# A change to a kernel

A Trainium2 kernel in raw Bass. Each change is traced through the code before it is run; then its result is given, and at the end why.

## The inputs

From the reference program:

~~~python
D_MODEL = 1024
BATCH = 1
SEQ = 512
DEPTH = 2
DEC_BATCH = 8
DEC_SEQ = 1
PAST_LEN = 2048
PAGE_SIZE = 128
HEAD_DIM = 64
N_HEADS_A = D_MODEL // 256
N_HEADS_B = D_MODEL // 256
N_HEADS_C = D_MODEL // 256
DK_B = 128
DV_B = 128
DIL_PATTERNS = ((128, 1), (512, 4), (2048, 16))
WIN_MAX = 2048
ROPE_THETA = 10000.0
CONV_K = 4
DELTA_CHUNK = 64
SB_BLOCK = 128
SB_QK_SCALE = 0.3
PEER_HEADS = 8
PEER_KEYS = 128
PEER_TOPK = 16
PEER_KEY_DIM = 128
PEER_EXPERTS = PEER_KEYS * PEER_KEYS
PEER_BLOCK = 128
RMS_EPS = 1e-6
A_W = N_HEADS_A * HEAD_DIM
B_QK = N_HEADS_B * DK_B
B_V = N_HEADS_B * DV_B
C_W = N_HEADS_C * HEAD_DIM
CONV_CH = 2 * B_QK + B_V
IN_SPLITS = (A_W, A_W, A_W, B_QK, B_QK, B_V, B_V, N_HEADS_B, N_HEADS_B, C_W, C_W, C_W)
N_IN = 3 * A_W + 2 * B_QK + 2 * B_V + 2 * N_HEADS_B + 3 * C_W
kernel_name = 'hybrid_dilated_delta_stickbreak_peer_step'
~~~

The reference program's inputs, by name, type and shape:

~~~text
x_prompt: float32 [1, 512, 1024]
x_sample: float32 [8, 1, 1024]
cache_win_k: float32 [2, 8, 2048, 4, 64]
cache_win_v: float32 [2, 8, 2048, 4, 64]
cache_sb_k: float32 [2, 160, 128, 4, 64]
cache_sb_v: float32 [2, 160, 128, 4, 64]
state_conv: float32 [2, 8, 3, 1536]
state_delta: float32 [2, 8, 4, 128, 128]
page_table: int32 [8, 16]
c_prompt: float32 [1, 1024]
c_sample: float32 [8, 1024]
w_ada: float32 [2, 1024, 6144]
b_ada: float32 [2, 6144]
norm1_g: float32 [2, 1024]
norm2_g: float32 [2, 1024]
w_in: float32 [2, 1024, 3592]
b_q_c: float32 [2, 256]
b_k_c: float32 [2, 256]
qnorm_a: float32 [2, 64]
knorm_a: float32 [2, 64]
conv_w: float32 [2, 4, 1536]
a_log: float32 [2, 4]
dt_bias: float32 [2, 4]
gnorm_b: float32 [2, 128]
w_out: float32 [2, 1024, 1024]
peer_wq: float32 [2, 1024, 1024]
peer_keys: float32 [2, 8, 2, 128, 64]
peer_u: float32 [2, 16384, 1024]
peer_v: float32 [2, 16384, 1024]
~~~

## The kernel

This version passes the check below. Parts that the changes do not touch are left out, as marked.

~~~python
from contextlib import ExitStack
import numpy as np
import concourse.bass as bass
from concourse import mybir
P = 128
D = 1024
KD = D // P
SEQ = 512
NT = SEQ // P
TILES = NT + 1
NB = 8
DEPTH = 2
# ... lines 13 to 97 left out
    put("row", np.tile(r[:, None], (1, 8)))
# ... lines 99 to 120 left out
        self.sample = rows == NB
        self.n = rows if self.sample else P * self.nt
        self.first = not self.sample and tiles[0] == 0
        self.last = not self.sample and tiles[-1] == NT - 1
# ... lines 125 to 128 left out
        self.rows, self.x, self.sample = rows, x, sample
GR = 12
# ... lines 131 to 140 left out
def build(nc, ins, outs):
    x_prompt, x_sample = ins["x_prompt"], ins["x_sample"]
    with ExitStack() as ctx:
        def sem(name):
            return ctx.enter_context(nc.semaphore(name))
# ... lines 146 to 151 left out
        loaded = sem("loaded")
# ... lines 153 to 158 left out
        gathered = [sem(f"gathered{i}") for i in range(GR)]
        freed_by_dve = sem("freed_by_dve")
        freed_by_pe = sem("freed_by_pe")
# ... lines 162 to 168 stand in the diff
        weights_turned = sem("weights_turned")
        diag_ready = sem("diag_ready")
        flushed = sem("flushed")
# ... lines 172 to 209 left out
        G_ = [AR.room(D) for _ in range(GR)]
# ... lines 211 to 224 left out
        vec, act_, pe_, sp_, pool_ = nc.vector, nc.scalar, nc.tensor, nc.sync, nc.gpsimd
        AR.at = WK
        C9 = AR.room(D)
        with nc.Block() as block:
            @block.sync
            def _(sp):
                sp.dma_start(C9[0:NB, :], ins["c_sample"]).then_inc(loaded, 16)
                sp.dma_start(C9[NB:NB + 1, :], ins["c_prompt"]).then_inc(loaded, 16)
                sp.dma_start(CN, ins["consts"]).then_inc(loaded, 16)
                sp.dma_start(X[:, 0:NT, :], x_prompt[0].rearrange("(t p) d -> p t d", p=P)).then_inc(loaded2, 16)
                sp.dma_start(X[0:NB, NT, :], x_sample.rearrange("b s d -> (b s) d")).then_inc(loaded2, 16)
                sp.dma_start(nc_page_table, ins["page_table"].rearrange("b j -> (b j)").unsqueeze(0)).then_inc(loaded2, 16)
                sp.wait_ge(loaded2, 48).then_inc(loaded2, -48)
            @block.scalar
            def _(act):
                act.wait_ge(loaded, 48).then_inc(loaded, -48)
# ... lines 241 to 253 left out
        def choose(l, r, lists, T, sc, index, gt, to_act, from_act, to_pe=None):
# ... lines 255 to 318 left out
            if to_pe is not None:
                vec.sem_inc(to_pe, 1)
# ... lines 321 to 332 left out
        DELTA_CHUNKS = 6
# ... lines 334 to 498 left out
        def lane(tag, ps):
            loaded = sem("loaded_" + tag)
# ... lines 501 to 521 left out
            pages_ready = sem("pages_ready_" + tag)
            paged = [sem(f"{tag}_paged{i}") for i in range(2 if tag == "sample" else 0)]
            half_landed = [sem(f"{tag}_half_landed{i}") for i in range(4 if tag == "sample" else 0)]
            half_free = [sem(f"{tag}_half_free{i}") for i in range(2 if tag == "sample" else 0)]
# ... lines 526 to 531 stand in the diff
                BA = [AR.room(width, rows=R9) for _ in range(2)]
                NG = [AR.room(width, rows=R9) for _ in range(2)]
                MT = [AR.room(width, rows=R9) for _ in range(2)]
                wa = ins["w_ada"][l].rearrange("(k p) n -> p k n", p=P)
                chunks = (end - begin) // width
                ring = len(W)
                cols = lambda n: slice(begin + n * width, begin + (n + 1) * width)
                gain = lambda n: {1: "norm1_g", 4: "norm2_g"}.get((begin + n * width) // D)
                ticks = chunks + 3
                def sp():
                    for t in range(ticks):
# ... lines 543 to 547 left out
                        for n in (0, 1) if t == 0 else [t + 1]:
                            if n < chunks:
# ... lines 550 to 552 left out
                                sp_.dma_start(BA[n % 2], ins["b_ada"][l][cols(n)].partition_broadcast(R9)).then_inc(k_landed[n % 2], 16)
                                if gain(n):
                                    at = (begin + n * width) % D
                                    sp_.dma_start(NG[n % 2], ins[gain(n)][l][at:at + width].partition_broadcast(R9)).then_inc(k_landed[n % 2], 16)
# ... lines 557 to 577 left out
                def dve():
                    for t in range(ticks):
                        n = t - 1
                        if 0 <= n < chunks:
                            vec.wait_ge(pe2dve, 1).then_inc(pe2dve, -1)
                            vec.sem_inc(w_used, 1)
# ... lines 584 to 589 left out
                            vec.sem_inc(dve_free, 1)
# ... lines 591 to 593 left out
                            vec.sem_inc(dve2sp, 1)
# ... lines 595 to 597 left out
            def norm(u, shift, H, HT, SEG, SQ, SMALL, ahead):
# ... lines 599 to 601 left out
                def sp():
                    sp_.dma_start(SEG[0:r, :], modulation_rows(u.l, u, shift * D, (shift + 2) * D)).then_inc(loaded, 16)
# ... lines 604 to 622 left out
                def dve():
                    for t in range(ticks):
                        i = t - 1
                        if i == 0:
                            vec.wait_ge(act2dve, 1).then_inc(act2dve, -1)
                            vec.wait_ge(loaded, 16).then_inc(loaded, -16)
                        if 0 <= i < nt:
                            h = H[i][0:r, :]
                            vec.scalar_tensor_tensor(h, X[0:r, u.tiles[i], :], RS[:, i:i + 1], SEG[0:r, D:2 * D], ALU.mult, ALU.mult).then_inc(dve_own, 1)
                            vec.wait_ge(dve_own, 1).then_inc(dve_own, -1)
                            vec.tensor_tensor(h, h, SEG[0:r, 0:D], ALU.add).then_inc(dve2pe, 1)
# ... lines 634 to 651 left out
            def project(u, m, s=None):
# ... lines 653 to 662 left out
                tap = {i: f for f, i in feature_at.items()}
# ... lines 664 to 669 left out
                def destinations(g):
# ... lines 671 to 681 left out
                    if kind == "aq":
                        return [(m_.QKA[0:r, i, 0:AW], 0, CW_)]
                    if kind == "ak":
# ... lines 685 to 691 stand in the diff
                            c = groups[t - 1][0] + ring
                            sp_.dma_start(*w_in_tile(u.l, m.W, c)).then_inc(w_landed[c % ring], 16)
                        if spill and t - 2 in of_samples:
# ... lines 695 to 700 left out
                        yield
                def pe():
                    for t in range(ticks):
# ... lines 704 to 710 stand in the diff
                            lo, hi, _ = CHUNKS[c]
                            if begins:
                                pe_.wait_ge(w_landed[c % ring], 16).then_inc(w_landed[c % ring], -16)
                            if t >= BANKS:
                                pe_.wait_ge(act_free, 1).then_inc(act_free, -1)
                            for k in range(KD):
                                if kind == "feature":
                                    off = i * P - (lo - 768)
                                    last = pe_.matmul(ps[t % BANKS][:, 0:wide], m.W[c % ring][:, k, off:off + P], m.HT[:, k, 0:wide],
# ... lines 720 to 730 left out
                def act():
                    for t in range(ticks):
# ... lines 733 to 735 left out
                        if 0 <= g < len(groups):
                            act_.wait_ge(pe2act, 1).then_inc(pe2act, -1)
                            if groups[g][4]:
                                act_.sem_inc(w_used, 1)
# ... lines 740 to 746 left out
                            else:
# ... lines 748 to 757 left out
                                if out_to_dram:
                                    last.then_inc(act_own, 1)
                                    act_.wait_ge(act_own, 1).then_inc(act_own, -1)
                                    act_.sem_inc(act_free, 1)
                                    act_.sem_inc(act2sp, 1)
# ... lines 763 to 767 left out
                        f = tap.get(t - 3)
                        if f is not None:
# ... lines 770 to 772 left out
                def dve():
                    for t in range(ticks):
                        if t == 0:
                            if u.first:
# ... lines 777 to 783 stand in the diff
                        f = tap.get(t - 2)
                        if f is not None:
                            vec.wait_ge(act2dve, 1).then_inc(act2dve, -1)
                            y = T[f % 3]
# ... lines 788 to 853 left out
            def small_loads(u, m):
# ... lines 855 to 858 left out
                sp_.dma_start(m.BC[0:r, 0:AW], ins["b_q_c"][u.l].partition_broadcast(r)).then_inc(loaded2, 16)
                sp_.dma_start(m.BC[0:r, AW:2 * AW], ins["b_k_c"][u.l].partition_broadcast(r)).then_inc(loaded2, 16)
                sp_.dma_start(m.AL[0:r, :], ins["a_log"][u.l].partition_broadcast(r)).then_inc(loaded2, 16)
                sp_.dma_start(m.DT[0:r, :], ins["dt_bias"][u.l].partition_broadcast(r)).then_inc(loaded2, 16)
                sp_.dma_start(m.GN[0:r, :], ins["gnorm_b"][u.l].partition_broadcast(r)).then_inc(loaded2, 16)
            SMALL_LOADS = 13
            def heads(u, m):
# ... lines 866 to 869 left out
                SQ = m.HS[0:r, 0:nt * 512].rearrange("p (t h e) -> p t h e", t=nt, h=8)
# ... lines 871 to 895 left out
                def dve():
                    for t in range(ticks):
                        if t == 0:
# ... lines 899 to 903 left out
                            vec.sem_inc(dve2sp, 1)
                            if not u.sample:
                                vec.sem_inc(dve2pe, 1)
# ... lines 907 to 911 left out
                        if t == 2:
# ... lines 913 to 925 left out
                            vec.sem_inc(dve2sp, 1)
                            if not u.sample:
                                vec.sem_inc(dve2pe, 1)
# ... lines 929 to 976 left out
            def attend_a(u, m):
# ... lines 978 to 1010 left out
                def dve():
                    for t in range(ticks):
# ... lines 1013 to 1020 left out
                        if 0 <= k < len(items):
# ... lines 1022 to 1025 left out
                            vec.sem_inc(dve_free, 1)
# ... lines 1027 to 1233 left out
            def delta_inverse(u, m):
# ... lines 1235 to 1267 left out
                def dve():
                    for t in range(ticks):
                        n = (t - 5) // 2
                        if t >= 5 and t % 2 == 1 and n < len(rounds):
                            v, i = rounds[n]
                            vec.wait_ge(pe2dve, 1).then_inc(pe2dve, -1)
                            if v == 0:
                                vec.tensor_tensor(H4(m.R[:, i, :]), bc(ident, 1, NH), H4(ps[n % 2][:, :]), ALU.subtract)
                                vec.tensor_tensor(H4(m.T[:, i, :]), bc(ident, 1, NH), H4(m.LM[n % 2]), ALU.subtract).then_inc(dve_own, 1)
# ... lines 1277 to 1281 left out
                        if t % 2 == 1 and n < len(rounds):
                            v, i = rounds[n]
                            vec.tensor_tensor(H4(m.LM[n % 2]), H4(m.L[:, i, :]), bc(cst("levels")[:, v * P:(v + 1) * P], 1, NH), ALU.mult).then_inc(dve2pe, 1)
                        yield
                return ticks, {"pe": pe, "dve": dve, "act": act}
            def delta_scan(u, m):
# ... lines 1288 to 1328 left out
                def dve():
                    for t in range(ticks):
                        if t == 0:
                            if u.first:
                                vec.memset(S, 0.0).then_inc(dve2pe, 1)
                            else:
                                vec.sem_inc(dve2pe, 1)
# ... lines 1336 to 1357 left out
            def gated_norm(u, m, ahead):
                r, nt = u.rows, u.nt
                o = m.O[0:r, :, AW:3 * AW]
                SQ = m.NSQ[0:r]
# ... lines 1362 to 1393 left out
            def out_projection(u, m):
# ... lines 1395 to 1400 left out
                def sp():
                    for t in range(ticks):
                        if t == 0:
                            sp_.dma_start(m.GP1[0:r, :], modulation_rows(u.l, u, 2 * D, 3 * D)).then_inc(loaded, 16)
# ... lines 1405 to 1471 left out
            def queries(u, m):
# ... lines 1473 to 1518 left out
                def act():
                    for t in range(ticks):
# ... lines 1521 to 1525 left out
                        if 0 <= h < PH:
                            act_.wait_ge(pe2act, 1).then_inc(pe2act, -1)
                            if h % 2 == 1:
                                act_.sem_inc(w_used, 1)
# ... lines 1530 to 1539 left out
            def queries_sample(u, m):
# ... lines 1541 to 1577 left out
                def act():
                    for t in range(ticks):
# ... lines 1580 to 1583 left out
                        if t == PH + 2:
                            act_.wait_ge(pe2act, 1).then_inc(pe2act, -1)
                            act_.sem_inc(w_used, 4)
# ... lines 1587 to 1595 left out
            def choose_tile(u, m, i=0, apart=False):
                ticks = CHOOSE_YIELDS + 3
                after = CHOOSE_YIELDS + 2
                def dve():
                    if u.sample:
                        steps = choose(u.l, SROWS, 1, PICKS_S, m.SCS, IDI_S, GT_S, dve2act, act2dve)
                    else:
                        steps = choose(u.l, P, PH, PICKS, SC[i], IDI[u.sets + i], GT[u.sets + i], dve2act, act2dve, None if apart else dve2pe)
                    for t in range(ticks):
                        if t != CHOOSE_YIELDS:
                            next(steps, None)
                        if t == after and u.sample:
                            vec.wait_ge(act2dve, 1).then_inc(act2dve, -1)
                            vec.sem_inc(chosen_sample, 1)
                        if t == after and apart:
                            vec.sem_inc(index_ready, 1)
                        if t == after and not u.sample and not apart:
                            vec.wait_ge(pe2dve, 1).then_inc(pe2dve, -1)
                            vec.tensor_copy(u.IDT[i], ps[2][:, 0:P]).then_inc(dve_own, 1)
                            vec.wait_ge(dve_own, 1).then_inc(dve_own, -1)
                            vec.sem_inc(chosen, 1)
                        yield
                def act():
                    gt = GT_S[0:SROWS] if u.sample else GT[u.sets + i]
                    for t in range(ticks):
                        if t == CHOOSE_YIELDS:
                            act_.wait_ge(dve2act, 1).then_inc(dve2act, -1)
                            act_.activation(gt, gt, ACT.Exp).then_inc(act2dve, 1)
                        if t == after and u.sample:
                            act_.wait_ge(pe2act, 1).then_inc(pe2act, -1)
                            act_.copy(H2S[0:SROWS, 0:GBLK], ps[0][0:SROWS, :])
                            act_.copy(H2S[0:SROWS, GBLK:D], ps[1][0:SROWS, :]).then_inc(act2dve, 1)
                        yield
                def pe():
                    for t in range(ticks):
                        if t == 0 and u.sample:
                            for half in range(2):
                                last = pe_.matmul(ps[half][0:SROWS, :], cst("replicate", NB), m.H[0][0:NB, half * GBLK:(half + 1) * GBLK],
                                                  start=True, stop=True)
                            last.then_inc(pe2act, 1)
                        if t == CHOOSE_YIELDS and not u.sample and not apart:
                            pe_.wait_ge(dve2pe, 1).then_inc(dve2pe, -1)
                            pe_.transpose(ps[2][:, 0:P], PICKS.IDX, ident).then_inc(pe2dve, 1)
                        yield
                return ticks, {"dve": dve, "act": act, "pe": pe}
            def turn_index(u, i):
                def pe():
                    pe_.wait_ge(index_ready, 1).then_inc(index_ready, -1)
                    pe_.transpose(ps[2][:, 0:P], PICKS.IDX, ident).then_inc(pe2dve, 1)
                    yield
                    yield
                def dve():
                    yield
                    vec.wait_ge(pe2dve, 1).then_inc(pe2dve, -1)
                    vec.tensor_copy(u.IDT[i], ps[2][:, 0:P]).then_inc(dve_own, 1)
                    vec.wait_ge(dve_own, 1).then_inc(dve_own, -1)
                    vec.sem_inc(chosen, 1)
                    yield
                return 2, {"dve": dve, "pe": pe}
            def pick(b):
                return ident[0:NB, b:b + 1].broadcast_to([NB, P])
            def delta_sample(u, m):
# ... lines 1658 to 1665 left out
                def sp():
                    for t in range(-ahead, ticks):
                        if t == -ahead:
                            sp_.dma_start(m.CWR, ins["conv_w"][l].rearrange("j (c p) -> (j c) p", p=P)).then_inc(loaded, 16)
                            sp_.dma_start(m.ST, ins["state_conv"][l].rearrange("b j c -> (b j) c")).then_inc(loaded, 16)
                            for b in range(0, NB, 2):
                                sp_.dma_start(m.SD[:, b * NH:(b + 2) * NH, :], ins["state_delta"][l, b:b + 2].rearrange("b h k v -> k (b h) v")).then_inc(loaded2, 16)
                            sp_.dma_start(outs["conv_sample"][l, :, 0:2], ins["state_conv"][l, :, 1:3]).then_inc(stored, 16)
# ... lines 1674 to 1701 left out
                def pe():
                    for t in range(-ahead, ticks):
# ... lines 1704 to 1709 left out
                        if t == 1:
                            pe_.wait_ge(loaded, 32).then_inc(loaded, -32)
# ... lines 1712 to 1806 left out
            def windows_sample(u, m):
# ... lines 1808 to 1876 left out
                def act():
                    for t in range(ticks):
                        b = t - 1
                        if 0 <= b < NB:
# ... lines 1881 to 1885 left out
                            act_.sem_inc(act_free, 1)
                            act_.sem_inc(act2dve, 1)
# ... lines 1888 to 1894 left out
                def dve():
                    for t in range(ticks):
# ... lines 1897 to 1903 left out
                        if 0 <= b < NB:
# ... lines 1905 to 1909 left out
                            vec.sem_inc(k_used, 1)
                            vec.sem_inc(dve2act, 1)
# ... lines 1912 to 1929 left out
                        if 0 <= b < NB:
                            vec.wait_ge(pe2dve, 1).then_inc(pe2dve, -1)
                            vec.sem_inc(v_used, 1)
# ... lines 1933 to 1938 left out
            def sticks_sample(u, m):
# ... lines 1940 to 1964 left out
                def sp():
                    for t in range(ticks):
                        if t == 0 and by_pool:
                            sp_.dma_start(m.IDP, ins["page_table"].rearrange("b j -> (b j)").partition_broadcast(P)).then_inc(loaded, 16)
# ... lines 1969 to 2021 left out
                def act():
                    for t in range(ticks):
                        if t < NB // 2:
                            for b in (2 * t, 2 * t + 1):
# ... lines 2026 to 2028 left out
                                act_.sem_inc(act_free, 1)
                                act_.sem_inc(query_ready, 1)
# ... lines 2031 to 2050 left out
                def dve():
                    for t in range(ticks):
                        if t == 0 and by_pool:
                            vec.wait_ge(loaded, 16).then_inc(loaded, -16)
                            vec.tensor_copy(m.PF, m.IDP).then_inc(dve_own, 1)
                            vec.wait_ge(dve_own, 1).then_inc(dve_own, -1)
                            vec.tensor_scalar(m.PF, m.PF, float(P), cst("row")[:, 0:1], ALU.mult, ALU.add).then_inc(dve_own, 1)
# ... lines 2058 to 2060 left out
                        if n >= 0 and n % 2 == 0 and n // 2 < NB:
                            b = n // 2
                            vec.wait_ge(pe2dve, 1).then_inc(pe2dve, -1)
                            vec.sem_inc(half_free[1], 1)
                            vec.tensor_tensor(m.OD[b], ps[b % 2][0:NH, 0:AW], cst("head_diag", NH), ALU.mult).then_inc(dve2pe, 1)
                        if t == keys + 3:
# ... lines 2067 to 2069 left out
                            src, step = m.WS, 1
                            while step < PAGES:
# ... lines 2072 to 2075 left out
                                src, step = dst, 2 * step
# ... lines 2077 to 2082 left out
                        if 0 <= h < keys:
# ... lines 2084 to 2093 left out
                            vec.sem_inc(half_free[half], 1)
                            if h == keys - 1:
                                vec.sem_inc(dve2act, 1)
                        yield
                return ticks, {"sp": sp, "pe": pe, "act": act, "dve": dve, "pool": pool if by_pool else None}
            def rows_back(u, m):
                def sp():
                    for dst, lo, hi in ((m.PZ[0:NB, 0, :], 2304, 2816), (m.BA[0:NB, 0, :], 2816, 2824), (m.QKC[0:NB, 0, :], 2824, 3336),
                                        (m.VC[0:NB, 0, :], 3336, 3592), (m.QKA[0:NB, 0, :], 0, 512), (m.VA[0:NB, 0, :], 512, 768)):
                        sp_.dma_start(dst, ROWS[:, lo:hi]).then_inc(loaded, 16)
                    yield
                    sp_.wait_ge(loaded, 96).then_inc(loaded, -96)
                    yield
                return 2, {"sp": sp}
            def after_lane(it, stages):
                def waits(eng):
                    def program():
                        eng.wait_ge(it.stage_over, 4 * stages)
# ... lines 2112 to 2121 left out
            def walk(stages, number, name, eng):
                for ticks, programs, _ in stages:
# ... lines 2124 to 2134 left out
                    eng.sem_inc(stage_over, 1)
# ... lines 2136 to 2139 left out
            def token_mixers(u, m, s=None):
# ... lines 2141 to 2145 left out
                first_w = lambda: [sp_.dma_start(*w_in_tile(u.l, m.W, c)).then_inc(w_landed[c], 16) for c in range(len(m.W))]
                first_w_out = lambda: [sp_.dma_start(*w_out_tile(u.l, e.W, j)).then_inc(w_landed[j], 16) for j in range(len(e.W))]
                again = norm(u, 3, e.H, e.HT, e.SEG, e.SQJ, e.SMALL, lambda: keys_ahead(u, e))
                if u.sample:
                    delta, windows = paced(delta_sample(u, m), 80), paced(windows_sample(u, m), 80)
                    cached = paced(sticks_sample(u, sticks), 170)
# ... lines 2152 to 2158 stand in the diff
                        paced(delta_inverse(u, m), 64), paced(delta_scan(u, m), 18), paced(gated_norm(u, e, first_w_out), 9),
                        paced(out_projection(u, e), 36), paced(again, 14), paced(queries(u, e), 40),
                        paced(choose_tile(u, e, 0), 59), paced(choose_tile(u, e, 1), 59)]
            it = Room()
            it.modulate, it.token_mixers, it.walk, it.ps, it.walked = modulate, token_mixers, walk, ps, 0
            it.sample_norm, it.rows_back, it.after_lane, it.after_experts, it.stage_over = sample_norm, rows_back, after_lane, after_experts, stage_over
            it.choose_tile, it.turn_index = choose_tile, turn_index
            return it
        tables = [ins[n].rearrange("l e d -> (l e) d") for n in ("peer_u", "peer_v")]
# ... lines 2168 to 2173 left out
        def paced(stage, length):
            ticks, programs = stage
            return ticks, programs, length
        def when(stages, lo, hi):
            whole = sum(length for _, _, length in stages)
            at, times = 0.0, []
            for ticks, _, length in stages:
# ... lines 2181 to 2183 left out
        class Walked:
            owners = []
            by_dve = 0
# ... lines 2187 to 2193 stand in the diff
            batches = [b for phase in phases for which, b, rows, _, _ in phase if which == "v" and rows[0] == 0]
            for phase in phases:
                for which, b, rows, _, _ in phase:
# ... lines 2197 to 2207 left out
            owners = Walked.owners
            for b in batches:
                b.of_dot, b.of_row = {}, {}
            for b in batches:
                first = [rows for phase in phases for which, other, rows, _, _ in phase if which == "u" and other is b][0]
                b.ahead = len(first) % b.n
            for k, b in enumerate(batches):
                b.turn = number + k
                b.AV = AV[b.turn % 2]
# ... lines 2217 to 2223 stand in the diff
                    b.begin_at = step + 1
                if which == "u" and not b.sample and n == b.ahead + FLUSH_AFTER:
                    b.copy_at, b.from_psum = step + COPY_AFTER, n + COPY_AFTER + PSUM_AFTER
                if which == "u":
                    Walked.by_dve += 1
                    owners.append(("dve", Walked.by_dve))
                else:
                    Walked.by_pe += 1
                    owners.append(("pe", Walked.by_pe))
                    b.last_by_pe = Walked.by_pe
                if which == "v" and n == b.n - 1:
                    b.flush_at = step + FLUSH_AFTER
            due = {}
            for step, (which, b, n) in enumerate(walked):
                if which == "v" and n % 4 == 3:
# ... lines 2239 to 2244 stand in the diff
                b.dots_before = 0
                if begins - b.begin_at <= HEAD:
                    b.turn_at = b.begin_at + 1
                elif before == "v" and not other.sample:
                    b.turn_at = begins + FLUSH_AFTER
                else:
                    b.turn_at = begins
                    b.dots_before = owners[other.of_dot[other.n - 1]][1]
# ... lines 2253 to 2260 left out
            def pool():
                for step, (which, b, n) in enumerate(walked):
# ... lines 2263 to 2265 left out
                    if g >= GR:
                        who, count = owners[g - GR]
                        pool_.wait_ge(freed_by_dve if who == "dve" else freed_by_pe, count)
# ... lines 2269 to 2274 left out
            def sp():
                for step in range(steps):
                    which, b, n = at_step(step)
                    if which == "v" and n == 0 and not b.sample and b.part == 0:
                        if b.turn > 1:
                            sp_.wait_ge(added, b.turn)
                        sp_.dma_start(GP, modulation_rows(b.l, Unit(b.l, [0]), 5 * D, 6 * D)).then_inc(gain_loaded, 16)
                    if which == "v" and n == 0 and b.sample:
                        if b.turn > 0:
                            sp_.wait_ge(added, b.turn)
                        sp_.dma_start(ACC[0:NB, :], MODD[b.l][0:NB, 5 * D:6 * D]).then_inc(sample_gain_loaded, 16)
                    for done in batches:
                        if done.l == DEPTH - 1 and not done.sample and step == min(done.flush_at + 2, steps - 1):
                            sp_.wait_ge(added, done.turn + 1)
                            sp_.dma_start(done.y, done.x).then_inc(stored, 16)
                    yield
            def dve():
                gain_here = False
                def flush(b, first):
# ... lines 2294 to 2296 left out
                    else:
                        vec.wait_ge(freed_by_pe, b.last_by_pe)
# ... lines 2299 to 2307 left out
                    vec.sem_inc(flushed, 1)
                    vec.tensor_tensor(b.x, b.x, ACC[0:r, :], ALU.add).then_inc(dve_own, 1)
                    vec.wait_ge(dve_own, 1).then_inc(dve_own, -1)
                    vec.sem_inc(added, 1)
                for step in range(steps):
                    which, b, n = at_step(step)
                    for done in batches:
                        if done.flush_at == step:
                            flush(done, not done.sample and not gain_here)
                            gain_here = gain_here or not done.sample
                    if which == "u":
                        g = b.of_dot[n]
                        vec.wait_ge(gathered[g % GR], landed(g))
                        row = G_[g % GR][0:b.parts, :]
                        if b.hp is not None and n == b.from_psum:
# ... lines 2323 to 2331 stand in the diff
                            w = done.AV[0:done.parts, 0:done.n]
                            vec.tensor_tensor(w, w, done.gate, ALU.mult).then_inc(dve_own, 1)
                            vec.wait_ge(dve_own, 1).then_inc(dve_own, -1)
                            if done.sample:
                                if done.previous is not None:
                                    vec.wait_ge(freed_by_pe, done.previous.last_by_pe)
                                vec.memset(DR, 0.0).then_inc(dve_own, 1)
                                vec.wait_ge(dve_own, 1).then_inc(dve_own, -1)
                                vec.tensor_reduce(SELECT, ident.rearrange("p (j r) -> p r j", j=4)[:, 0:NB, :], AX, ALU.add).then_inc(dve_own, 1)
# ... lines 2341 to 2347 stand in the diff
                for step in range(steps):
                    which, b, n = at_step(step)
                    for done in batches:
                        if not done.sample and done.hp is not None and step == done.copy_at:
                            if not last and done.banks_left > 0:
                                act_.wait_ge(flushed, done.banks_left)
                            if not last and done.dots_left > 0:
                                act_.wait_ge(freed_by_dve, done.dots_left)
                            for i in range(2):
# ... lines 2357 to 2363 stand in the diff
                            act_.wait_ge(weights_turned, 1).then_inc(weights_turned, -1)
                            act_.copy(WT, ps[6][:, 0:P]).then_inc(act_own, 1)
                            act_.wait_ge(act_own, 1).then_inc(act_own, -1)
                            if done.clears:
                                act_.wait_ge(cleared, 1).then_inc(cleared, -1)
                            done.diagonals = 0
                    if which == "v":
# ... lines 2371 to 2373 left out
                        while b.sample and n >= 1 and b.diagonals < min(b.n, n + LEAD + 1):
                            mine = b.diagonals
                            order = owners[b.of_row[mine]][1]
                            if mine >= NDG:
                                act_.wait_ge(freed_by_pe, order - NDG)
                            act_.activation(DG[mine % NDG][0:b.parts, 0:NB], b.mark, ACT.Copy, scale=b.AV[0:b.parts, mine:mine + 1]).then_inc(diag_ready, 1)
                            b.diagonals += 1
                        while not b.sample and step > b.turn_at and b.diagonals < min(QUAD, n // 4 + 2):
                            r = b.diagonals
                            if r >= NDR:
                                act_.wait_ge(freed_by_pe, owners[b.of_row[4 * (r - NDR) + 3]][1])
# ... lines 2385 to 2389 left out
                    for b, r in due.get(step, []):
                        if b.sample and r == b.n // 4 - 1:
                            act_.wait_ge(freed_by_pe, b.last_by_pe)
# ... lines 2393 to 2396 left out
            def pe():
                for step in range(steps):
                    which, b, t = at_step(step)
                    for done in batches:
                        if not done.sample and step == done.turn_at:
                            pe_.wait_ge(gated, 1).then_inc(gated, -1)
                            if done.turn > 0:
                                pe_.wait_ge(flushed, done.turn)
                            if done.dots_before > 0:
                                pe_.wait_ge(freed_by_dve, done.dots_before)
# ... lines 2407 to 2412 stand in the diff
                                pe_.wait_ge(gathered[g % GR], landed(g))
                            for i in range(2):
                                for j in range(4):
# ... lines 2416 to 2418 left out
                                    if i == 1:
                                        last.then_inc(freed_by_pe, 1)
# ... lines 2421 to 2430 left out
                        for i in range(2):
                            for j in range(4):
                                last = pe_.matmul(ps[6 + i][j * QUAD:(j + 1) * QUAD, :], DR[:, r % NDR, j, :],
                                                  G_[b.of_row[4 * r + j] % GR][:, i * GBLK:(i + 1) * GBLK], start=(r == 0), stop=(r == QUAD - 1))
                                if i == 1:
                                    last.then_inc(freed_by_pe, 1)
                    yield
            return steps, {"pool": pool, "sp": sp, "dve": dve, "act": act, "pe": pe}
        def spread(stage, it, stages, lo, hi):
            ticks, programs = stage
            def begun(eng, program):
                def steps():
                    eng.wait_ge(it.stage_over, 4 * stages)
                    yield
                    yield from program()
                return steps
            engines = {"sp": sp_, "pe": pe_, "act": act_, "dve": vec}
            return ([lo + (hi - lo) * (n + 1) / (ticks + 1) for n in range(ticks + 1)],
                    {name: begun(engines[name], program) for name, program in programs.items()})
        def window(of_prompt, of_sample, phases, meanwhile=([], {})):
# ... lines 2451 to 2507 left out
        LP, LS, LM = lane("prompt", ps[0:6]), lane("sample", ps[6:8]), lane("modulation", ps[0:2])
# ... lines 2509 to 2520 left out
        rest_of_samples = [paced(LS.after_lane(LP, LP.walked + 2), 2)] + LS.token_mixers(samples[0], rooms[0])
        block_of([window(LP.token_mixers(units[0], m, own)[:-1],
                         [([paced(LS.sample_norm(samples[0], rooms[0][0], m.HT), 8)], 0.0, 0.022), ([paced(rest, 50)], 0.022, 0.256),
                          (rest_of_samples, 0.264, 1.0)], [], late)])
        expert_windows = []
        for k, u in enumerate(units):
            a, b = (tile_batch(u, i) for i in range(2))
            all_of = lambda which, b, lo=0.0, hi=1.0: (which, b, range(b.n), lo, hi)
# ... lines 2529 to 2535 stand in the diff
                    own = Room()
                    own.u, own.m, own.normed = samples[1], rooms[1][0], None
# ... lines 2538 to 2545 stand in the diff
                LS.ps[:] = ps[0:2]
                of_sample = [paced(LS.after_lane(LP, LP.walked), 1), paced(LS.rows_back(samples[1], rooms[1][0]), 4)] + LS.token_mixers(samples[1], rooms[1])
                expert_windows.append(window([], [(of_sample, 0.0, 0.8)], phases[:-1] + [[all_of("v", b), all_of("u", s, 0.65, 1.0)], [all_of("v", s)]]))
# ... lines 2549 to 2564 left out
def kernel(**inputs):
# ... lines 2566 to 2570 left out
    arrays, ins, outs = {}, {}, {}
    for name in _INS + ["consts"]:
        a = constants() if name == "consts" else _np.ascontiguousarray(inputs[name])
        arrays[f"in_{name}_dram"] = a
        ins[name] = nc.dram_tensor(f"in_{name}_dram", a.shape, _mybir.dt.from_np(a.dtype), kind="ExternalInput").ap()
    for name, shape in _OUTS:
        outs[name] = nc.dram_tensor(f"out_{name}_dram", shape, _mybir.dt.from_np(_np.dtype("float32")), kind="ExternalOutput").ap()
# ... lines 2578 to 2580 left out
~~~

## The check

Each version is built for the chip and then run in the instruction-level simulator with its race detector on. The run must end, and the outputs must be finite and agree with the reference within bounds. A version can fail by a data race, a semaphore race, a deadlock, NaN or inf, wrong values, a read of memory that it has not written, or a refusal by the build. The simulator fills memory that was never written with NaN and refuses most reads of bytes that still belong to an earlier tile.

## Change 1, to the kernel above

~~~diff
--- before.py
+++ after.py
@@ -162,7 +162,6 @@
         chosen = sem("chosen")
         chosen_sample = sem("chosen_sample")
         index_ready = sem("index_ready")
-        dots_done = sem("dots_done")
         cleared = sem("cleared")
         gelu_done = sem("gelu_done")
         gated = sem("gated")
@@ -526,6 +525,7 @@
             weights_ready = sem("weights_ready_" + tag)
             args_ready = sem("args_ready_" + tag)
             query_ready = sem("query_ready_" + tag)
+            taps_landed = sem("taps_landed") if tag == "prompt" else None
             def modulate(l, W, width, begin=0, end=MOD):
                 mark = AR.at
                 R9 = NB + 1
@@ -685,7 +685,6 @@
                         return [(m_.QKA[0:r, i, AW:2 * AW], 0, CW_)]
                     return [((m_.VC if kind == "cv" else m_.VA)[0:r, i, :], 0, CW_)]
                 def sp():
-                    sp_.dma_start(m.CWR, ins["conv_w"][u.l].rearrange("j (c p) -> (j c) p", p=P)).then_inc(loaded, 16)
                     for t in range(ticks):
                         if 0 <= t - 1 < len(groups) and groups[t - 1][4] and groups[t - 1][0] + ring < len(CHUNKS):
                             sp_.wait_ge(w_used, 1).then_inc(w_used, -1)
@@ -704,7 +703,7 @@
                         if t == 0:
                             if s is not None and s.normed is not None:
                                 pe_.wait_ge(*s.normed)
-                            pe_.wait_ge(loaded, 16).then_inc(loaded, -16)
+                            pe_.wait_ge(taps_landed, 16).then_inc(taps_landed, -16)
                             pe_.transpose(ps[4][:, 0:KW * CC], m.CWR, ident[0:KW * CC, 0:KW * CC]).then_inc(pe2dve, 1)
                         if t < len(groups):
                             c, kind, i, begins, ends = groups[t]
@@ -777,7 +776,7 @@
                                 vec.memset(m.BT[:, :, 0:3], 0.0).then_inc(dve2act, 1)
                             else:
                                 vec.tensor_copy(m.BT[:, :, 0:3], TAIL).then_inc(dve2act, 1)
-                        if t == 1:
+                        if t == min(tap) + 2:
                             vec.wait_ge(pe2dve, 1).then_inc(pe2dve, -1)
                             vec.tensor_copy(m.CW, ps[4][:, 0:KW * CC].rearrange("p (j c) -> p j c", j=KW)).then_inc(dve_own, 1)
                             vec.wait_ge(dve_own, 1).then_inc(dve_own, -1)
@@ -2152,7 +2151,8 @@
                     return [paced(heads(u, m), 14)] + ([cached, delta, windows] if u.l == 0 else [delta, windows, cached]) + [
                             paced(gated_norm(u, e, first_w_out), 6), paced(out_projection(u, e), 30), paced(again, 8),
                             paced(queries_sample(u, e), 35), paced(choose_tile(u, e), 20)]
-                begin = norm(u, 0, m.H1, m.HT, m.SEG, m.SQJ, m.SMALL, first_w)
+                taps = lambda: sp_.dma_start(m.CWR, ins["conv_w"][u.l].rearrange("j (c p) -> (j c) p", p=P)).then_inc(taps_landed, 16)
+                begin = norm(u, 0, m.H1, m.HT, m.SEG, m.SQJ, m.SMALL, lambda: (taps(), first_w()))
                 before = [paced(sample_norm(s.u, m, m.HT), 8)] if s is not None and s.normed is None else []
                 return before + [paced(begin, 14), paced(project(u, m, s), 120 if s else 102), paced(unit_lengths(u, m), 31), paced(heads(u, m), 19),
                         paced(attend_a(u, m), 18 + 6 * u.t0), paced(attend_c(u, m), 41 + 20 * u.t0), paced(delta_chunks(u, m), 30),
@@ -2187,7 +2187,7 @@
             by_pe = 0
             batches = 0
         def experts(phases, last=False):
-            walked = []
+            walked, last_stretch = [], last
             for phase in phases:
                 rows = [(lo + (hi - lo) * (n // 4 + 1) / (b.n // 4), i, n, which, b) for i, (which, b, rows, lo, hi) in enumerate(phase) for n in rows]
                 walked += [(which, b, n) for _, _, n, which, b in sorted(rows, key=lambda row: row[:3])]
@@ -2217,7 +2217,7 @@
                 b.sums = ps[4:6] if last and b.sample else ps[6:8]
             for k, b in enumerate(batches):
                 b.previous = batches[k - 1] if k > 0 else None
-                b.clears = not b.sample and k > 0 and b.previous.sample
+                b.clears = not b.sample and (b.previous.sample if k > 0 else b.turn == 0)
             for step, (which, b, n) in enumerate(walked):
                 (b.of_dot if which == "u" else b.of_row)[n] = at + step
                 if which == "u" and n == b.n - 1:
@@ -2239,6 +2239,7 @@
                     due.setdefault(step + LAG, []).append((b, n // 4))
             for b in batches:
                 if b.sample:
+                    b.begin_at = max(b.begin_at, [step for step, row in enumerate(walked) if row == ("v", b, 0)][0] - 1)
                     continue
                 begins = [step for step, row in enumerate(walked) if row == ("v", b, 0)][0]
                 before, other, _ = walked[begins - 1]
@@ -2323,9 +2324,6 @@
                             vec.wait_ge(tokens_in_psum, 1).then_inc(tokens_in_psum, -1)
                         h = b.hp if b.hp is not None and n >= b.from_psum else b.h
                         vec.tensor_tensor_reduce(row, row, h, 1.0, 0.0, ALU.mult, ALU.add, b.AV[0:b.parts, n:n + 1]).then_inc(freed_by_dve, 1)
-                        if n == b.n - 1:
-                            vec.wait_ge(freed_by_dve, owners[g][1])
-                            vec.sem_inc(dots_done, 1)
                     for done in batches:
                         if step == done.begin_at + 1:
                             vec.wait_ge(gelu_done, 1).then_inc(gelu_done, -1)
@@ -2341,7 +2339,8 @@
                                 vec.wait_ge(dve_own, 1).then_inc(dve_own, -1)
                             vec.sem_inc(gated, 1)
                             if not done.sample and done.clears:
-                                vec.wait_ge(freed_by_pe, done.previous.last_by_pe)
+                                if done.previous is not None:
+                                    vec.wait_ge(freed_by_pe, done.previous.last_by_pe)
                                 vec.memset(DR, 0.0).then_inc(cleared, 1)
                     yield
             def act():
@@ -2357,7 +2356,7 @@
                                 i_ = act_.copy(done.hp[:, i * GBLK:(i + 1) * GBLK], done.h[:, i * GBLK:(i + 1) * GBLK])
                             i_.then_inc(tokens_in_psum, 1)
                         if step == done.begin_at:
-                            act_.wait_ge(dots_done, 1).then_inc(dots_done, -1)
+                            act_.wait_ge(freed_by_dve, owners[done.of_dot[done.n - 1]][1])
                             w = done.AV[0:done.parts, 0:done.n]
                             act_.activation(w, w, ACT.Gelu).then_inc(gelu_done, 1)
                         if not done.sample and step == done.turn_at + 1:
@@ -2407,6 +2406,8 @@
                             pe_.transpose(ps[6][:, 0:P], done.AV, ident).then_inc(weights_turned, 1)
                     for b, r in due.get(step, []):
                         if b.sample:
+                            if r == 0 and b.turn > 0 and not last_stretch:
+                                pe_.wait_ge(flushed, b.turn)
                             pe_.wait_ge(diag_ready, 4).then_inc(diag_ready, -4)
                             for j in range(4):
                                 g = b.of_row[4 * r + j]
@@ -2529,7 +2530,7 @@
             phases = [[all_of("u", a)], [("u", b, range(HEAD), 0.0, 1.0)], [all_of("v", a)], [("u", b, range(HEAD, b.n), 0.0, 1.0)], [all_of("v", b)]]
             if k == 0:
                 s = sample_batch(0)
-                phases = [[all_of("u", s)], [all_of("u", a), all_of("v", s, 0.3, 0.6)], [all_of("v", a)], [all_of("u", b)], [all_of("v", b)]]
+                phases = [[all_of("u", s)], [all_of("u", a)], [all_of("v", a)], [all_of("u", b), all_of("v", s, 0.3, 0.6)], [all_of("v", b)]]
             if k < 3:
                 own = None
                 if k == 2:
@@ -2538,8 +2539,8 @@
                 first = [paced(LP.after_experts(Walked.batches), 1)] if k > 0 else []
                 stages, meanwhile = first + LP.token_mixers(units[k + 1], prompt_room(units[k + 1]), own), ([], {})
                 if k == 0:
-                    stages.insert(DELTA_CHUNKS + 1, paced(LP.turn_index(u, 1), 2))
-                    meanwhile = spread(LM.choose_tile(u, None, 1, True), LP, LP.walked, 0.29, 0.465)
+                    stages.insert(DELTA_CHUNKS, paced(LP.turn_index(u, 1), 2))
+                    meanwhile = spread(LM.choose_tile(u, None, 1, True), LP, LP.walked, 0.262, 0.425)
                 expert_windows.append(window(stages, [], phases, meanwhile))
             else:
                 s = sample_batch(1)
~~~

### Trace

1. The hunks in order.
 - `dots_done` is deleted, and `taps_landed` is added for the prompt lane.
 - The `m.CWR` load leaves `project`'s `sp`. PE waits on `taps_landed` instead of `loaded`.
 - The DVE copy of `ps[4]` into `m.CW` moves from tick 1 to `min(tap) + 2`.
 - `taps()` is issued in the `ahead` callback of the first norm, before `first_w()`.
 - `last_stretch` aliases `last`. `b.clears` also covers turn 0, with a guard on `previous`.
 - A sample's `begin_at` is delayed to its first v step minus 1.
 - DVE drops its wait and increment at the last dot. ACT waits on `freed_by_dve`.
 - PE waits on `flushed` before a sample's first rows.
 - In window 0, v of s moves from beside u a to beside u b. `turn_index` moves one stage earlier and the spread becomes 0.262 to 0.425.

2. `taps_landed`. One DMA adds 16 per prompt unit, and `pe_.wait_ge(taps_landed, 16).then_inc(taps_landed, -16)` takes it once in `project`. The token mixers call `project` only on the prompt path, so the `None` of the sample lane is never used. `loaded` loses one +16 and one -16 together, and the norm's own wait for `SEG` still takes 16. A 16-step wait on a dedicated semaphore is what the Trainium skill's DMA page asks for. The next unit's DMA comes after a whole chain of stages that follows PE's wait. The balance closes.

3. Can `m.CWR` be overwritten between the norm and the transpose, or overwrite something live? The DMA is issued where `first_w` already writes `m.W`, in the same stage. The layout of `CWR` against `H1`, `SQJ` and `SEG` is left out, so an alias cannot be excluded. No printed line shows one.

4. CW tick. The first use of the taps is at `f = tap.get(t - 2)`, so at t = min(tap) + 2, and the copy stands before that block in the same tick. It ends with a `dve_own` wait. The single `pe2dve` increment printed in `project` is the transpose. Does `ps[4]` hold that long? Matmuls go to `ps[t % BANKS]`, and BANKS is left out. With BANKS at most 4 the bank is never reused. With 5 or more, PE would write `ps[4]` at t = 4 with only an `act_free` wait, which never ordered it after the DVE read, even with the copy at tick 1. The printed lines point to 4 or fewer.

5. Removal of `dots_done`. Each dot does `.then_inc(freed_by_dve, 1)` on DVE, and owners count 1, 2, 3 and so on without reset. ACT waits for `owners[done.of_dot[done.n - 1]][1]`, which is the count of the last dot, and the increment rides on the engine instruction, so it means completion. DVE touches AV next only after `gelu_done`, which follows that ACT wait. The removed DVE wait guarded nothing else printed, since the transpose in `ps[6]` follows `gated`, which follows gelu. Closed.

6. New order of batches in window 0. `batches` lists v phases: [a, s, b], with turns 0, 1, 2 and AV[0], AV[1], AV[0]. Dots of s write AV[1] first, and a writes AV[0]. b writes AV[0] after v a. Could b's first dot overtake PE's transpose of a's AV? Its gather slot waits for the row 12 earlier, a v row of a, which PE multiplies only after WT. Closed. AV[1] stays untouched until v s.

7. Gelu and gate of s. The new `begin_at` is first v step - 1, in the fourth phase, so the order is a, s, b on ACT and DVE. Can ACT's `gelu_done` for s arrive before DVE takes a's? s's dots are long finished, so that wait does not hold ACT. But ACT first passes a's `weights_turned`, from PE after `gated`, from DVE after it took a's `gelu_done`. Closed. For b, ACT waits for b's last dot, which DVE issues after taking s's.
 `gated` has the same shape: PE takes a's before DVE flushes a, which precedes s's increment. The consumer of s's `gated` is in left-out lines, but s's rows must finish before DVE's flush of s, and b's increment is later.

8. DR. a has turn 0, so `clears` is true: DVE skips the wait because `previous` is None, does the memset and increments `cleared`. ACT waits `cleared` at turn_at + 1 before any diagonal. s: `done.previous` is a, so DVE waits `a.last_by_pe` before its memset. b: `previous.sample` is true, so it waits s's last PE count, clears and increments. Three clears and two `cleared` pairs match. Without the new clause a would have met a DR that was not cleared.

9. PSUM sums. a and s both use `ps[6:8]`. PE for s, r == 0: `pe_.wait_ge(flushed, b.turn)` with turn 1, met by a's flush. That is before s in DVE order, since v s starts about 0.3 into the u b phase. b's turn waits for flushed 2, s's flush. `last_stretch` is needed because `last` is assigned inside `pe`, and it is a valid closure. In the last window it switches the wait off, where the sums are `ps[4:6]`.

10. Token copies. `hp` seems to share banks with the sums, because ACT waits `flushed` by `banks_left`. u b now runs beside v s. Would the copy collide or wait for s for ever? `hp` and `banks_left` are set in left-out lines. But the old window had a as turn 1 with previous s and v s at 0.3 to 0.6 beside u a, the same relation as b and s now. A rule relative to the previous batch or to interleaving carries over; a rule tied to one turn would not. It stays a residual risk. New a has u alone and no earlier flush, and the `> 0` guards skip the waits.

11. SP. For a, GP is loaded with no wait because `b.turn > 1` is false. For s, `added` at least 1 is met by a, and then `ACC[0:NB]` is loaded. a's use of ACC ended before that, and b's flush follows s's on DVE. `gain_here` is set at a and stays for b. Closed.

12. `turn_index`. Lengths for unit 1 (t0 = 2) before it: 14 + 102 + 31 + 19 + 30 + 81 = 277. The rest is 2 + 30 + 64 + 18 + 9 + 36 + 14 + 40 + 59 + 59 = 331, so the total is 608. The stage runs from 0.456 to 0.459. The choice ends at 0.425, so DVE issues `index_ready` before it waits on `pe2dve`. Does u b begin too soon? It starts at (n_s + 256) / (2 n_s + 512) = 0.5 for any n_s, if tile batches have 128 rows. The index is turned at 0.459, before DVE's first dot of b. In the old place, 307/608 = 0.505 would have been late, so the move is required and made. No cycle.

13. Earlier start of the choice: 0.262 × 608 = 159, in `heads` (147 to 166), where 0.29 began in `attend_a`. If `PICKS` or its lists shared bytes with heads' scratch this would race. Their allocation is left out. `begun` still waits for unit 0's stages.

14. Weighing. Every printed chain closes. The riskiest new access is s's accumulation in `ps[6:8]` after a, closed by `pe_.wait_ge(flushed, b.turn)`. A data race through unseen buffer or `hp` placement is the leading alternative, then a deadlock. The forecast is a pass.

Verdict before the run: it passes the check (chance of passing: 73 in 100).

### Result

The version passed the check.

## Why change 1 passed

A near version deadlocked:

~~~text
DeadlockException: Deadlock detected!
simulate(): machine quiescent with 6 timeline(s) still parked — deadlock:
  Core 0: DVE waits for PE, PE waits for ACT, ACT waits for DVE.
  Core 0: DVE is stuck at I-29538 (Memset, kernel.py:2339): freed_by_pe (Sem120) is 0 and must be >= 128. PE I-18045 (Matmult, kernel.py:2437) would add 1, but comes 208 instructions after I-17830, where PE is stuck; 1055 more instructions would add to it.
[cut]
~~~

From that version to this one:

~~~diff
--- before.py
+++ after.py
@@ -163,5 +163,4 @@
         chosen_sample = sem("chosen_sample")
         index_ready = sem("index_ready")
-        dots_done = sem("dots_done")
         cleared = sem("cleared")
         gelu_done = sem("gelu_done")
@@ -2241,4 +2240,5 @@
             for b in batches:
                 if b.sample:
+                    b.begin_at = max(b.begin_at, [step for step, row in enumerate(walked) if row == ("v", b, 0)][0] - 1)
                     continue
                 begins = [step for step, row in enumerate(walked) if row == ("v", b, 0)][0]
@@ -2325,7 +2325,4 @@
                         h = b.hp if b.hp is not None and n >= b.from_psum else b.h
                         vec.tensor_tensor_reduce(row, row, h, 1.0, 0.0, ALU.mult, ALU.add, b.AV[0:b.parts, n:n + 1]).then_inc(freed_by_dve, 1)
-                        if n == b.n - 1:
-                            vec.wait_ge(freed_by_dve, owners[g][1])
-                            vec.sem_inc(dots_done, 1)
                     for done in batches:
                         if step == done.begin_at + 1:
@@ -2360,5 +2357,5 @@
                             i_.then_inc(tokens_in_psum, 1)
                         if step == done.begin_at:
-                            act_.wait_ge(dots_done, 1).then_inc(dots_done, -1)
+                            act_.wait_ge(freed_by_dve, owners[done.of_dot[done.n - 1]][1])
                             w = done.AV[0:done.parts, 0:done.n]
                             act_.activation(w, w, ACT.Gelu).then_inc(gelu_done, 1)
@@ -2543,6 +2540,6 @@
                 stages, meanwhile = first + LP.token_mixers(units[k + 1], prompt_room(units[k + 1]), own), ([], {})
                 if k == 0:
-                    stages.insert(DELTA_CHUNKS + 1, paced(LP.turn_index(u, 1), 2))
-                    meanwhile = spread(LM.choose_tile(u, None, 1, True), LP, LP.walked, 0.29, 0.465)
+                    stages.insert(DELTA_CHUNKS, paced(LP.turn_index(u, 1), 2))
+                    meanwhile = spread(LM.choose_tile(u, None, 1, True), LP, LP.walked, 0.262, 0.425)
                 expert_windows.append(window(stages, [], phases, meanwhile))
             else:
~~~

The riskiest place is the new batch order. Batches are listed by their v phases, so a comes before s and `done.previous` of s is a. Before clearing `DR` for s, DVE executes `vec.wait_ge(freed_by_pe, done.previous.last_by_pe)`, a count of 128, the whole of a's v rows.

In the near version `begin_at` of s stayed at `step + 1` after its last dot. DVE reached that wait in the u phase of a, at `begin_at + 1`, with most of a's dots still behind it in its own queue. a's rows need those dots, then ACT's Gelu, then PE. The message fits: DVE is stuck at a Memset with `freed_by_pe` 0 against 128, and DVE waits for PE, PE for ACT, ACT for DVE. ACT's exact wait is cut.

The passing line `b.begin_at = max(b.begin_at, ... - 1)` moves s to just before its own first v row, after all of a's dots and v steps. That reverses the order of Gelu: a's now comes first although s's dots end first. A bare `dots_done` count would have let s's increment meet a's wait (not run). ACT therefore waits on `owners[done.of_dot[done.n - 1]][1]`, the absolute count of that batch's last dot. The rule, that an in-order engine must not wait for work needing its own later instructions, follows from code and message.

On a chip. No chip run of this version is shown, and a pass in the simulator leaves that open.

The trace in hindsight. One aside in step 4 is false: with BANKS at 5 or more, `if t >= BANKS:` gives PE no `act_free` wait at all at t = 4, and the conclusion there stands without it. Step 7 decided it: it put s's `begin_at` at its first v step minus 1 and found the order a, s, b on ACT and DVE. Step 8 named the exact wait, "DVE waits `a.last_by_pe` before its memset", but did not ask whether PE could reach that count while DVE stood there, which is the cycle the near version met. Step 5 showed the replacement for `dots_done` is sound without saying why a plain count would mispair. Steps 3, 4, 10 and 13 rested on left-out layouts, on BANKS and on the placing of `hp`; the pass settles these only as the simulator checks them.

To carry over. When batches are reordered, recompute every `previous`-based wait, and check that the engine that waits has already issued all that the awaited count depends on; where two batches' completions change order, check that a shared counting semaphore still pairs each wait with its own batch.
